# A change to a kernel

A Trainium2 kernel in raw Bass. Each change is traced through the code before it is run; then its result is given, and at the end why.

## The inputs

From the reference program:

~~~python
D_MODEL = 1024
BATCH = 1
SEQ = 512
DEPTH = 2
N_MIXERS = 2
RMS_EPS = 1e-6
ROPE_THETA = 10000.0
NEG_INF = -1e30
N_NSA_LAYERS = (DEPTH + 1) // 2
N_MLA_LAYERS = DEPTH // 2
NSA_HEADS = 16
NSA_HEAD_DIM = D_MODEL // NSA_HEADS
NSA_KV_GROUPS = 4
NSA_HEADS_PER_GROUP = NSA_HEADS // NSA_KV_GROUPS
CMP_LEN = 32
CMP_STRIDE = 16
CMP_CHUNKS = CMP_LEN // CMP_STRIDE
CMP_HIDDEN = 128
SEL_LEN = 64
SEL_RATIO = SEL_LEN // CMP_STRIDE
SEL_TOPK = 16
SEL_FORCE = 1e4
WINDOW = 512
NSA_Q_BLOCK = 64
NSA_Q_DIM = NSA_HEADS * NSA_HEAD_DIM
NSA_KV_DIM = NSA_KV_GROUPS * NSA_HEAD_DIM
NSA_IN_DIM = NSA_Q_DIM + 6 * NSA_KV_DIM + 3 * NSA_HEADS
MLA_HEADS = 8
MLA_NOPE_DIM = 128
MLA_ROPE_DIM = 64
MLA_V_DIM = 128
MLA_Q_LORA = 256
MLA_KV_LORA = 256
MLA_IN_DIM = MLA_Q_LORA + MLA_KV_LORA + MLA_ROPE_DIM
ATTN_Q_BLOCK = 128
MOE_GROUPS = 8
MOE_EXPERTS_PER_GROUP = 8
MOE_EXPERTS = MOE_GROUPS * MOE_EXPERTS_PER_GROUP
MOE_TOP_K = 2
MOE_FF = 256
MOE_BLOCK = 128
~~~

The reference program's inputs, by name, type and shape:

~~~text
x: float32 [1, 512, 1024]
norm_mix: float32 [2, 1024]
norm_ffn: float32 [2, 1024]
nsa_w_in: float32 [1, 1024, 2608]
nsa_cmp_pos: float32 [1, 2, 32, 64]
nsa_cmp_w1: float32 [1, 2, 2048, 128]
nsa_cmp_w2: float32 [1, 2, 128, 64]
nsa_q_norm: float32 [1, 64]
nsa_k_norm: float32 [1, 3, 64]
nsa_w_out: float32 [1, 1024, 1024]
mla_w_in: float32 [1, 1024, 576]
mla_q_lat_norm: float32 [1, 256]
mla_kv_lat_norm: float32 [1, 256]
mla_w_uq: float32 [1, 256, 1536]
mla_w_ukv: float32 [1, 256, 2048]
mla_q_nope_norm: float32 [1, 128]
mla_q_rope_norm: float32 [1, 64]
mla_k_nope_norm: float32 [1, 128]
mla_k_rope_norm: float32 [1, 64]
mla_w_out: float32 [1, 1024, 1024]
moe_w_group: float32 [2, 1024, 8]
moe_b_group: float32 [2, 8]
moe_w_expert: float32 [2, 1024, 64]
moe_b_expert: float32 [2, 64]
moe_w_gate: float32 [2, 64, 1024, 256]
moe_w_up: float32 [2, 64, 1024, 256]
moe_w_down: float32 [2, 64, 256, 1024]
~~~

## The kernel

This version passes the check below. Parts that the changes do not touch are left out, as marked.

~~~python
from contextlib import ExitStack
import numpy as np
import concourse.bass as bass
from concourse import mybir
F32 = mybir.dt.float32
I32 = mybir.dt.int32
BF16 = mybir.dt.bfloat16
F16 = mybir.dt.float16
U32 = mybir.dt.uint32
ALU = mybir.AluOpType
ACT = mybir.ActivationFunctionType
AX = mybir.AxisListType.X
P = 128
D = 1024
S = 512
TILES = S // P
KD = D // P
LAYERS = 2
EPS = 1e-6
NEG = -1e30
GROUPS = 8
PER_GROUP = 8
EXPERTS = GROUPS * PER_GROUP
ROUTER = GROUPS + EXPERTS
TOPK = 2
FF = 256
ROWS = S * TOPK
CHUNKS = ROWS // P
BLOCK = 64
DEAL = 4
SLOTS = 7
RING = 4
EXTRA = RING
# ... lines 34 to 39 stand in the diff
SHARE = 4
NSA_HEADS = KV_GROUPS * SHARE
DH = 64
CMP_LEN = 32
CMP_STRIDE = 16
N_CMP = S // CMP_STRIDE - 1
CMP_SLOTS = 32
CMP_HIDDEN = 128
GROUP_IN = (SHARE + 4) * DH
Q_COLS = SHARE * DH
NORMED = Q_COLS + 2 * DH
UNITS = KV_GROUPS * TILES
PAIRS = NSA_HEADS // 2
PAIR_STEPS = 2 * TILES
ATTEND = PAIRS * PAIR_STEPS
GATES = 3 * NSA_HEADS
HEADS = 8
NOPE = 128
ROPE = 64
QK = NOPE + ROPE
VDIM = 128
LORA = 256
MLA_IN = 2 * LORA + ROPE
MLA_PAIRS = HEADS // 2
MLA_UNITS = MLA_PAIRS * TILES
MLA_STEPS = MLA_PAIRS * TILES
KV_HEAD = NOPE + VDIM
MLA_SCALE = QK ** -0.5
class Chain:
    def __init__(self, engine, semaphore):
        self.engine, self.semaphore, self.count, self.turn = engine, semaphore, 0, None
    def value(self):
        if self.turn is None:
            return self.count
        return self.turn * self.each + self.count
    def __call__(self, instruction):
        self.mark(instruction)
        self.join()
    def enter(self, turn, each):
        self.turn, self.each, self.before = turn, each, self.count
    def leave(self, turns):
        assert self.count - self.before == self.each, (self.count - self.before, self.each)
        self.turn = None
        self.count = self.before + turns * self.each
# ... lines 84 to 88 left out
def build(nc, a, out, stages):
    with ExitStack() as ctx:
# ... lines 91 to 94 left out
        ps = ctx.enter_context(nc.psum_tensor("ps", [P, 8, 512], F32))
        arena = sb("arena", [P, SLOTS * SLOT])
        def places(stage, first, slots=1):
            at = (SHIFT * stage + first) % SLOTS
            assert at + slots <= SLOTS
# ... lines 100 to 354 left out
        x_loaded = [sem(f"x_loaded{t}") for t in range(TILES)]
        consts_ready = sem("consts_ready")
        pool_step = sem("pool_step")
        x_ready = sem("x_ready")
# ... lines 359 to 386 left out
        weights_loaded = [sem(f"weights_loaded{i}") for i in range(SLOTS)]
        down_part_loaded = [sem(f"down_part_loaded{u}") for u in range(PARTED)]
        block_ready = sem("block_ready")
        up_done = sem("up_done")
        silu_done = sem("silu_done")
        hid_done = sem("hid_done")
        hid_turned = sem("hid_turned")
        hidT_ready = sem("hidT_ready")
        down_done = sem("down_done")
        y_ready = sem("y_ready")
# ... lines 397 to 400 left out
        ex = [{n: sem(f"extra{l}_{n}") for n in
               ("loaded", "block", "up", "silu", "hid", "turned", "hidT", "down", "y", "written")}
# ... lines 403 to 409 left out
        FIRST = 2
        SENT = EXPERTS - 2
        SENT_PAIRS = SENT // 2
# ... lines 413 to 420 left out
        PARTS = (1, 1, 1, 1, 1, 3, 2)
# ... lines 422 to 426 left out
        def kept_bank(t):
            return (4, 6, 2, 0)[t]
# ... lines 429 to 448 left out
        def expert_weights(eng, l, e, u):
            w = a["moe_w"][l, e] if isinstance(e, int) else a["moe_w"][l, bass.ds(e, 1)].rearrange("e p n -> (e p) n")
            return eng.dma_start(places(l, u), w)
        block = ctx.enter_context(nc.Block())
        @block.sync
        def _(sp):
            def moe_loads(l):
                done = l * EXPERTS
                x, w = x_of[l], a["moe_w"]
                third = KD * FF
                def part(e, u, first, last):
                    return sp.dma_start(places(l, u)[:, first * third:last * third], w[l, e, :, first * third:last * third])
                if l == 0:
                    sp.wait_ge(unit_done, UNITS)
                    sp.wait_ge(c_scored, KV_GROUPS)
                else:
                    sp.wait_ge(c_done, TILES)
                expert_weights(sp, l, 0, 0).then_inc(weights_loaded[0], 16)
                if l == 0:
                    sp.wait_ge(c_probs, KV_GROUPS)
                else:
                    sp.wait_ge(keys_made, KEYS_STAGED)
                    sp.wait_ge(c_ready, TILES)
                expert_weights(sp, l, EXTRA, EXTRA).then_inc(weights_loaded[EXTRA], 16)
                sp.wait_ge(n_weighed, ATTEND + l * MLA_STEPS)
                for u in range(1, RING):
                    expert_weights(sp, l, u, u).then_inc(weights_loaded[u], 16)
                part(RING + 1, RING + 1, 2, 3).then_inc(weights_loaded[RING + 1], 16)
                part(RING + 2, RING + 2, 0, 1).then_inc(weights_loaded[RING + 2], 16)
                for t in range(TILES):
                    sp.wait_ge(x_ready, TILES * 2 * l + t + 1)
                    if t >= 1:
                        sp.wait_ge(x_kept, 16 * (TILES * l + t))
                    sp.dma_start(x_dram[t * P:(t + 1) * P, :], x[:, t, :]).then_inc(x_kept, 16)
                    if t == 1:
                        sp.wait_ge(first_rows_sent, 32 * (l + 1))
                        part(RING + 1, RING + 1, 0, 1).then_inc(weights_loaded[RING + 1], 16)
                sp.wait_ge(last_rows_sent, 32 * (l + 1))
                sp.wait_ge(logits_done, TILES * (l + 1))
                part(RING + 2, RING + 2, 1, 3).then_inc(weights_loaded[RING + 2], 16)
                part(RING + 1, RING + 1, 1, 2).then_inc(weights_loaded[RING + 1], 16)
                for u in range(PARTED):
                    sp.wait_ge(up_done, done + u + 1)
                    part(SLOTS + u, u, 0, 2).then_inc(weights_loaded[u], 16)
                    sp.wait_ge(down_done, done + u + 1)
                    part(SLOTS + u, u, 2, 3).then_inc(down_part_loaded[u], 16)
# ... lines 495 to 507 stand in the diff
                sp.wait_ge(extra_made, 16 * 2 * (l + 1))
                n = sp.value_load(extra_n[0:1, l:l + 1], min_val=0, max_val=MAX_EXTRA)
                with sp.If(n > 0):
                    sp.wait_ge(down_done, done + SENT)
                    sp.sem_inc(ex[l]["down"], 1)
                    with sp.Fori(0, n) as q:
                        e = sp.value_load(extra_t[0:1, l, 0, bass.ds(q, 1)], min_val=0, max_val=EXPERTS - 1)
                        sp.wait_ge(ex[l]["down"], q + 1)
                        expert_weights(sp, l, e, SHIFT).then_inc(ex[l]["loaded"], 16)
                    sp.wait_ge(ex[l]["down"], n + 1)
                    sp.sem_inc(y_seen, 1)
            mixers = [0]
            def mla_loads():
                sp.wait_ge(down_done, EXPERTS - 4)
                sp.dma_start(w_in, a["mla_w_in"].rearrange("(p k) n -> p k n", k=KD)).then_inc(mla_in_loaded, 16)
                sp.wait_ge(down_done, EXPERTS)
                sp.dma_start(mla_cols[:, :], a["mla_cols"]).then_inc(small_loaded, 16)
                sp.dma_start(mla_turn, a["rope"]).then_inc(small_loaded, 16)
                sp.dma_start(mla_gain, a["mla_gain"].partition_broadcast(P)).then_inc(small_loaded, 16)
                for c in range(CHUNKS):
                    sp.wait_ge(rows_landed[c], 32)
                sp.dma_start(w_uq, a["mla_w_uq"].rearrange("(c p) n -> p c n", p=P)).then_inc(mla_up_loaded, 16)
                sp.dma_start(w_ukv, a["mla_w_ukv"].rearrange("(c p) n -> p c n", p=P)).then_inc(mla_up_loaded, 16)
                sp.wait_ge(qk_taken, UNITS + MLA_UNITS)
                mixers[0] += 1
                sp.dma_start(mla_w_out, a["mla_w_out"]).then_inc(out_loaded, 16)
            def nsa_loads():
                x, hT = x_of[0], hT_of[0]
                sp.dma_start(mix_gain[:, :, :], a["mix_gain"]).then_inc(mix_gain_loaded, 16)
                for j in range(KD // 2):
                    sp.dma_start(hT[:, 2 * j:2 * j + 2, :], a["xT"][:, 2 * j:2 * j + 2, :]).then_inc(opener_loaded[j], 16)
                    if j == 0:
                        sp.dma_start(w_kv[:, 0], a["nsa_w_kv"][:, 0]).then_inc(kv_loaded[0], 16)
                sp.dma_start(w_kv[:, 1], a["nsa_w_kv"][:, 1]).then_inc(kv_loaded[1], 16)
                for t in range(TILES):
                    sp.dma_start(x[:, t, :], a["x"][t * P:(t + 1) * P, :]).then_inc(x_loaded[t], 16)
                sp.dma_start(w_kv[:, 2:KV_GROUPS], a["nsa_w_kv"][:, 2:KV_GROUPS]).then_inc(kv_loaded[2], 16)
                for name, tile in (("nsa_w_gates", w_gates), ("nsa_cmp_pos", kc_T[:, KV_GROUPS, 0:CMP_LEN]),
# ... lines 546 to 556 left out
                for part in range(ROWS // S):
                    sp.dma_start(ys_dram[part * S:(part + 1) * S, :], a["x"]).then_inc(rows_filled, 16)
# ... lines 559 to 562 left out
            for ph in range(PHASES):
                if ph not in stages:
                    continue
# ... lines 566 to 571 left out
            for t in range(TILES):
                sp.wait_ge(x_ready, TILES * (len(stages) - 1) + t + 1)
# ... lines 574 to 576 left out
        def _(pool):
# ... lines 578 to 582 left out
            step(pool.affine_select(out=ident[:, :], in_=ones[:, :], compare_op=ALU.is_equal, fill=0.0,
                                    base=0, pattern=[[-1, P]], channel_multiplier=1))
            step(pool.affine_select(out=below[:, :], in_=ones[:, :], compare_op=ALU.is_gt, fill=0.0,
                                    base=0, pattern=[[1, P]], channel_multiplier=-1))
            step(pool.iota(falling[:, :], pattern=[[-1, 8]], base=8, channel_multiplier=0,
                           allow_small_or_imprecise_dtypes=True))
            step(pool.iota(expert_no[:, :], pattern=[[1, EXPERTS]], base=0, channel_multiplier=0,
                           allow_small_or_imprecise_dtypes=True))
            pool.iota(part_no[:, :], pattern=[[0, 1]], base=0, channel_multiplier=1,
                      allow_small_or_imprecise_dtypes=True).then_inc(consts_ready, 1)
            step(pool.iota(code_no[:, :], pattern=[[-1, EXPERTS]], base=GROUPS * PER_GROUP + PER_GROUP, channel_multiplier=0,
                           allow_small_or_imprecise_dtypes=True))
            step(pool.iota(col_no[:, :], pattern=[[1, P]], base=0, channel_multiplier=0,
                           allow_small_or_imprecise_dtypes=True))
            step(pool.iota(chunk_no[:, :], pattern=[[P, CHUNKS]], base=0, channel_multiplier=0,
                           allow_small_or_imprecise_dtypes=True))
            step(pool.iota(token_no[:, :, :], pattern=[[0, TOPK], [P, TILES]], base=0, channel_multiplier=1,
                           allow_small_or_imprecise_dtypes=True))
            step(pool.memset(tri[:, :], 0.0))
            pool.affine_select(out=tri[:, :], in_=tri[:, :], compare_op=ALU.is_ge, fill=NEG,
                               base=0, pattern=[[-1, P]], channel_multiplier=1).then_inc(consts_ready, 1)
# ... lines 604 to 636 left out
            def moe_moves(l):
                base = l * EXPERTS
# ... lines 639 to 652 left out
                with pool.Fori(0, SENT_PAIRS) as i:
                    for u in range(2):
                        pool.wait_ge(y_ready, i * 2 + (l * SENT + u + 1))
# ... lines 656 to 661 left out
                for u in range(2):
                    pool.wait_ge(y_written[u], 16 * SENT_PAIRS * (l + 1))
                pool.wait_ge(extra_sent, l + 1)
                pool.wait_ge(sent_ready, l + 1)
                pool.wait_ge(block_ready, base + EXPERTS)
# ... lines 667 to 674 left out
            def norm_scales(n):
                for t in range(TILES):
                    pool.wait_ge(ssq_ready, squared(n - 1, t))
                    if n == 3:
                        pool.tensor_scalar(eps_of[:, t:t + 1], ssq[:, t, 0:1], EPS, EPS, ALU.add, ALU.mult).then_inc(rstd_ready, 1)
                        continue
# ... lines 681 to 698 left out
        def _(act):
            norms = [0]
            turns = [0]
            def turned_half(m, t):
                bank = 2 * (t % 2) if m in FFN_TURNS else kept_bank(t)
# ... lines 704 to 706 left out
            def norm_squares(layer=None):
                n, m = norms[0], turns[0]
                norms[0] += 1
                x = x_of[n // 2]
                def square(t):
                    if n == 0:
                        act.wait_ge(x_loaded[t], 16)
                        if t >= 2:
                            act.wait_ge(ssq_ready, t - 1)
                    else:
                        act.wait_ge(x_ready, TILES * n - TILES + t + 1)
# ... lines 718 to 731 left out
                turns[0] += 1
# ... lines 733 to 753 left out
            def moe_act(l):
# ... lines 755 to 759 left out
                base = l * EXPERTS
                def gate(done, u):
                    act.wait_ge(up_done, done + 1)
                    nc.scalar.activation(silu[:, :], ps[:, UP_BANKS[u], 0:P], ACT.Silu).then_inc(silu_done, 1)
                def turn_hidden(done):
                    act.wait_ge(hid_turned, done + 1)
                    nc.scalar.copy(hidT[:, :], ps[:, 1, 0:P]).then_inc(hidT_ready, 1)
# ... lines 767 to 772 left out
                gate(base, 0)
                chunk_half(2)
                turn_hidden(base)
                chunk_half(3)
                chunk_half(4)
                gate(base + 1, 1)
                chunk_half(5)
                turn_hidden(base + 1)
                chunk_half(6)
                chunk_half(7)
                with act.Fori(1, SENT_PAIRS) as i:
                    for u in range(2):
                        done = i * 2 + (base + u)
                        gate(done, u)
                        turn_hidden(done)
                n = act.value_load(extra_n[0:1, l:l + 1], min_val=0, max_val=MAX_EXTRA)
                s = ex[l]
                with act.If(n > 0):
                    for u in range(2):
                        act.wait_ge(y_written[u], 16 * SENT_PAIRS * (l + 1))
                    act.wait_ge(extra_made, 16 * 2 * (l + 1))
                    with act.Fori(0, n) as q:
                        row = act.value_load(extra_t[0:1, l, 1, bass.ds(q, 1)], min_val=0, max_val=ROWS - BLOCK)
                        act.wait_ge(s["up"], q + 1)
# ... lines 797 to 807 left out
                gate(base + SENT, 0)
                turn_hidden(base + SENT)
                act.wait_ge(shares_turned, l + 1)
                act.wait_ge(block_ready, base + EXPERTS)
                nc.scalar.copy(shares_T, ps[:, 4:6, :]).then_inc(shares_ready, 1)
                gate(base + SENT + 1, 1)
                turn_hidden(base + SENT + 1)
            def mla_act():
# ... lines 816 to 821 left out
                for t in range(TILES):
# ... lines 823 to 825 left out
                    for j, (lo, hi) in enumerate(((0, LORA), (LORA, 2 * LORA), (2 * LORA, MLA_IN))):
                        bank = ps[:, kept_bank(t), lo:hi] if j < 2 else ps[:, kept_bank(t) + 1, 0:ROPE]
# ... lines 828 to 890 left out
            def nsa_act():
# ... lines 892 to 910 left out
                def unit_columns(u, part):
                    g, t = u // TILES, u % TILES
                    bank = turn_banks(u)[part]
                    if part == 0:
# ... lines 915 to 997 left out
        def _(pe):
            norms = [0]
            def turn_tile(rows, t):
                pe.wait_ge(x_ready, TILES + t + 1)
                for half in range(2):
                    for k in range(4):
                        last = nc.tensor.transpose(
                            ps[:, kept_bank(t) + half, k * P:(k + 1) * P],
# ... lines 1006 to 1024 left out
                x = x_of[l]
                pe.wait_ge(out_added, l * OUT_PARTS + 2 * t + half + 1)
                if t >= 2:
                    pe.wait_ge(hT_dve if half else hT_act, n * TILES + t - 1)
                for k in range(4):
                    last = nc.tensor.transpose(ps[:, 2 * (t % 2) + half, k * P:(k + 1) * P],
                                               x[:, t, (half * 4 + k) * P:(half * 4 + k + 1) * P], ident[:, :])
                last.then_inc(h_turned, 1)
            def logits(l, n, t, half):
                if half == 0:
                    if t == 0:
                        pe.wait_ge(router_scaled, l + 1)
                    if t >= 2:
                        pe.wait_ge(logits_taken, l * TILES + t - 1)
                pe.wait_ge(hT_dve if half else hT_act, n * TILES + t + 1)
                for k in range(4 * half, 4 * half + 4):
                    last = nc.tensor.matmul(ps[:, 7, t % 2 * ROUTER:(t % 2 + 1) * ROUTER], hT_of[l][:, k, t * P:(t + 1) * P],
                                            w_router[:, k, :], start=(k == 0), stop=(k == KD - 1))
                if half == 1:
                    last.then_inc(logits_done, 1)
            def count_tile(l, t):
                pe.wait_ge(picks_ready, l * TILES + t + 1)
                nc.tensor.matmul(ps[:, 6, t * EXPERTS:(t + 1) * EXPERTS], below[:, :], pick[:, 2, t, :],
                                 start=(t == 0), stop=(t == 0))
                later = TILES - t
                last = nc.tensor.matmul(ps[:, 6, (t + 1) * EXPERTS:(TILES + 1) * EXPERTS].rearrange("p (t e) -> p t e", t=later),
                                        ones[:, :], pick[:, 2, t:t + 1, :].to_broadcast([P, later, EXPERTS]),
                                        start=(t == 0), stop=(t == TILES - 1))
                last.then_inc(counted, 1)
            def keep_busy(n):
                for _ in range(n):
                    nc.tensor.matmul(ps[:, 1, :].rearrange("p (i n) -> p i n", i=4), ident[:, :],
                                     ident[:, :].unsqueeze(1).to_broadcast([P, 4, P]), start=True, stop=True)
            def moe_pe(l):
                pe.wait_ge(hots_ready, l + 1)
                for c in range(TOPK * TILES):
                    last = nc.tensor.matmul(ps[:, 0, 0:CHUNKS], low_hot[:, c, :], high_hot[:, c, :],
                                            start=(c == 0), stop=(c == TOPK * TILES - 1))
                last.then_inc(inverted, 1)
# ... lines 1064 to 1074 stand in the diff
                    nc.tensor.transpose(ps[:, 1, 0:P], hid[:, :], ident[:, :]).then_inc(hid_turned, 1)
# ... lines 1076 to 1082 stand in the diff
                    finish(n, c)
                def turn_chunk(c):
                    pe.wait_ge(rows_landed[c], 32 * l + 16)
                    if c >= 2:
                        pe.wait_ge(xsT_act, l * CHUNKS + c - 1)
                        pe.wait_ge(xsT_dve, l * CHUNKS + c - 1)
                    for k in range(KD):
                        for half in range(2):
                            part = slice(half * BLOCK, (half + 1) * BLOCK)
                            last = nc.tensor.transpose(
                                ps[:, CHUNK_BANK + 2 * (c % 2) + half, :].rearrange("p (n k) -> p k n", k=KD)[:, k, :],
                                xs_in(c)[part].rearrange("p (m k) -> p k m", k=KD)[:, k, :], ident[part, part])
                    last.then_inc(chunk_turned, 1)
                turn_chunk(0)
                turn_chunk(1)
                up(0, 0, 0)
                turn_chunk(2)
                turn_hidden(0)
                turn_chunk(3)
                turn_chunk(4)
                finish(0, 0)
                up(1, 1, 0)
                turn_chunk(5)
                turn_hidden(1)
                turn_chunk(6)
                turn_chunk(7)
                finish(1, 1)
                up(FIRST, FIRST, 0)
                turn = 2 * SLOTS
                turns = (SENT - FIRST) // turn
                with pe.Fori(0, turns) as i:
# ... lines 1114 to 1126 stand in the diff
                with pe.If(n > 0):
                    with pe.Fori(0, n) as q:
                        pe.wait_ge(s["block"], q + 1)
                        pe.wait_ge(s["loaded"], q * 16 + 16)
                        expert(slot(l, SHIFT), x_block[:, 0], UP_BANKS[0]).then_inc(s["up"], 1)
                        pe.wait_ge(s["hid"], q + 1)
                        nc.tensor.transpose(ps[:, 1, 0:P], hid[:, :], ident[:, :]).then_inc(s["turned"], 1)
                        pe.wait_ge(s["hidT"], q + 1)
                        pe.wait_ge(y_ready, (l + 1) * SENT)
                        expert_down(slot(l, SHIFT)).then_inc(s["down"], 1)
                    pe.wait_ge(s["block"], n + 1)
                    pe.sem_inc(y_seen, 1)
                def kept_sums(t, u):
                    if u == 0 and t == 0:
                        pe.wait_ge(shares_ready, l + 1)
                    if t == 0:
                        pe.wait_ge(y_kept, 2 * l + u + 1)
                    for j in range(2):
                        rows = slice(j * BLOCK, (j + 1) * BLOCK)
                        last = nc.tensor.matmul(ps[:, kept_bank(t) + j, :], shares_T[rows, u, t * P:(t + 1) * P], y_sb[rows, u, :],
                                                start=(u == 0), stop=(u == 1))
                    if u == 1:
                        last.then_inc(kept_done, 1)
                n = SENT
                up(n, n, n // SLOTS)
                pe.wait_ge(shares_made, l + 1)
                for u in range(2):
                    for t in range(TILES):
                        last = nc.tensor.transpose(ps[:, 4 + u, t * P:(t + 1) * P], shares_at(l + 1)[:, u, t, :], ident[:, :])
                last.then_inc(shares_turned, 1)
                down(n, n)
                up(n + 1, n + 1, (n + 1) // SLOTS)
                kept_sums(0, 0)
                kept_sums(1, 0)
# ... lines 1161 to 1172 stand in the diff
                mixers[0] += 1
                pe.wait_ge(out_loaded, 16 * (n + 1))
                turn = norms[0]
                norms[0] += 1
                def product(t, half, ks):
                    m = 2 * t + half
                    if m >= OUT_BANKS and ks[0] == 0:
                        pe.wait_ge(out_added, n * OUT_PARTS + m - OUT_BANKS + 1)
                    for k in ks:
                        last = nc.tensor.matmul(ps[:, 4 + m % OUT_BANKS, :], hT_of[layer][:, k, t * P:(t + 1) * P],
                                                w[:, k, half * 512:(half + 1) * 512], start=(k == 0), stop=(k == KD - 1))
                    if ks[-1] == KD - 1:
                        last.then_inc(out_done, 1)
                for t in range(TILES):
                    product(t, 0, range(KD // 2))
                    if t >= 1:
                        turn_sums(layer, turn, t - 1, 1)
                    product(t, 0, range(KD // 2, KD))
                    if t >= 1:
                        logits(layer, turn, t - 1, 0)
                        logits(layer, turn, t - 1, 1)
                    product(t, 1, range(KD // 2))
                    turn_sums(layer, turn, t, 0)
                    product(t, 1, range(KD // 2, KD))
                    if t >= 1:
                        count_tile(layer, t - 1)
                logits(layer, turn, TILES - 1, 0)
                turn_sums(layer, turn, TILES - 1, 1)
                logits(layer, turn, TILES - 1, 1)
                keep_busy(4)
                count_tile(layer, TILES - 1)
                keep_busy(4)
            mixers = [0]
            def mla_pe():
                hT = hT_of[1]
                def turn_latents(t):
                    pe.wait_ge(c_ready, t + 1)
                    for j in range(4):
                        last = nc.tensor.transpose(ps[:, latent_bank(t), j * P:(j + 1) * P], c_rows[:, t % 2, j * P:(j + 1) * P], ident[:, :])
                    last.then_inc(c_turned, 1)
                def latents(t):
                    pe.wait_ge(hT_act, n * TILES + t + 1)
                    pe.wait_ge(hT_dve, n * TILES + t + 1)
                    for k in range(KD):
                        if t == 0:
                            pe.wait_ge(w_in_scaled, k + 1)
                        nc.tensor.matmul(ps[:, kept_bank(t), :], hT[:, k, t * P:(t + 1) * P], w_in[:, k, 0:2 * LORA],
# ... lines 1220 to 1222 left out
                    for k in range(KD):
                        last = nc.tensor.matmul(ps[:, kept_bank(t) + 1, 0:ROPE], hT[:, k, t * P:(t + 1) * P],
# ... lines 1225 to 1230 left out
                def unit_rows(u, part):
                    pair, t = u // TILES, u % TILES
                    bank = mla_bank(u)
                    if part == 0:
# ... lines 1235 to 1337 left out
            def nsa_pe():
# ... lines 1339 to 1382 left out
                def unit_columns(u, part):
                    bank = turn_banks(u)[part]
                    if part == 0:
# ... lines 1386 to 1539 left out
        def _(dve):
            step = Chain(dve, dve_step)
            norms = [0]
            turns = [0]
            def turned_half(m, t):
                bank = 2 * (t % 2) if m in FFN_TURNS else kept_bank(t)
# ... lines 1546 to 1648 left out
            def split_rows(l):
                v = nc.vector
                upto, start = count[:, 1], count[:, 2]
                pos8 = pos[:, :, :].rearrange("p k t -> p (k t)")
                wt8 = wt[:, :, :].rearrange("p k t -> p (k t)")
                step(v.scalar_tensor_tensor(out=kept_end[:, :], in0=start[:, SENT:EXPERTS], scalar=float(BLOCK),
                                            in1=upto[:, SENT:EXPERTS], op0=ALU.add, op1=ALU.min))
                for u in range(2):
                    first = start[:, SENT + u:SENT + u + 1]
                    step.mark(v.tensor_scalar(kept_in[:, u], pos8, kept_end[:, u:u + 1], None, ALU.is_lt))
                    step(v.tensor_scalar(kept_slot[:, u], pos8, first, None, ALU.subtract))
                    step(v.scalar_tensor_tensor(out=kept_in[:, u], in0=kept_slot[:, u], scalar=0.0, in1=kept_in[:, u],
                                                op0=ALU.is_ge, op1=ALU.mult))
                    step(v.scalar_tensor_tensor(out=kept_slot[:, u], in0=kept_slot[:, u], scalar=float(ROWS), in1=kept_in[:, u],
                                                op0=ALU.subtract, op1=ALU.mult))
                    step(v.tensor_scalar(kept_slot[:, u], kept_slot[:, u], float(ROWS), None, ALU.add))
                step(v.tensor_tensor(kept_in[:, 2], kept_in[:, 0], kept_in[:, 1], ALU.add))
                step(v.tensor_tensor(kept_in[:, 0], kept_in[:, 2], wt8, ALU.mult))
                step.mark(v.tensor_tensor(sent_wt[:, :], wt8, kept_in[:, 0], ALU.subtract))
                step(v.scalar_tensor_tensor(out=kept_in[:, 2], in0=kept_in[:, 2], scalar=float(4 * ROWS), in1=pos8,
                                            op0=ALU.mult, op1=ALU.add))
                v.tensor_copy(pos_u[:, :], kept_in[:, 2]).then_inc(sent_ready, 1)
            def spread_shares(l, u):
                v = nc.vector
                hits, shares_of = hits_at(l + 1), shares_at(l + 1)
                wt8 = wt[:, :, :].rearrange("p k t -> p (k t)")
                step(v.tensor_tensor(hits, col_no[:, 0:BLOCK].unsqueeze(1).to_broadcast([P, TOPK * TILES, BLOCK]),
                                     kept_slot[:, u].unsqueeze(2).to_broadcast([P, TOPK * TILES, BLOCK]), ALU.is_equal))
                step(v.tensor_tensor(hits, hits, wt8.unsqueeze(2).to_broadcast([P, TOPK * TILES, BLOCK]), ALU.mult))
                step(v.tensor_tensor(shares_of[:, u].rearrange("p t (j n) -> p t j n", j=2),
                                          hits[:, 0:TILES].unsqueeze(2).to_broadcast([P, TILES, 2, BLOCK]),
                                          hits[:, TILES:2 * TILES].unsqueeze(2).to_broadcast([P, TILES, 2, BLOCK]), ALU.add))
                if u == 1:
                    step.join()
                    v.engine_nop().then_inc(shares_made, 1)
# ... lines 1684 to 1698 left out
            def moe_dve(l):
                route(l)
                base = l * EXPERTS
                def join_hidden(u):
                    nc.vector.tensor_tensor(hid[:, :], silu[:, :], ps[:, UP_BANKS[u], P:2 * P], ALU.mult).then_inc(hid_done, 1)
                def keep_rows(i, u):
                    dve.wait_ge(down_done, i * 2 + (base + u + 1))
                    if l > 0 or not isinstance(i, int) or i > 0:
                        dve.wait_ge(y_written[u], i * 16 + 16 * SENT_PAIRS * l)
                    nc.vector.tensor_copy(row_now[:, u:u + 1], row_of[:, bass.ds(i * 2 + u, 1)])
                    nc.vector.tensor_copy(y_sb[:, u, :], ps[:, 2, :]).then_inc(y_ready, 1)
# ... lines 1710 to 1714 left out
                    rows = xsT[:, 0:BLOCK, :] if isinstance(where, int) else xsT[:, bass.ds(where, BLOCK), :]
                    return nc.vector.tensor_tensor(x_block[:, buffer].rearrange("p (a b) k -> p b a k", b=DEAL),
                                                   rows.rearrange("p (b a) k -> p b a k", b=DEAL),
                                                   moe_gain[:, l, :].unsqueeze(1).unsqueeze(1).to_broadcast([P, DEAL, BLOCK // DEAL, KD]),
                                                   ALU.mult)
                dve.wait_ge(tables_ready, l + 1)
                def chunk_half(c):
                    dve.wait_ge(chunk_turned, l * CHUNKS + c + 1)
                    nc.vector.tensor_copy(xsT[:, c * P + BLOCK:(c + 1) * P, :].rearrange("p n k -> p (n k)"),
                                          ps[:, CHUNK_BANK + 2 * (c % 2) + 1, :]).then_inc(xsT_dve, 1)
                def first_block(n, chunks):
                    dve.wait_ge(xsT_act, l * CHUNKS + chunks)
                    dve.wait_ge(xsT_dve, l * CHUNKS + chunks)
                    if n == 0:
                        deal_block(0, 0).then_inc(block_ready, 1)
                    else:
                        r = dve.value_load(start_i[0:1, l, n:n + 1], min_val=0, max_val=ROWS)
                        deal_block(r, n % 2).then_inc(block_ready, 1)
                chunk_half(0)
                first_block(0, 1)
                chunk_half(1)
                share_weights(l)
                dve.wait_ge(silu_done, base + 1)
                join_hidden(0)
                for c in range(2, 5):
                    chunk_half(c)
                first_block(1, 5)
                keep_rows(0, 0)
                dve.wait_ge(silu_done, base + 2)
                join_hidden(1)
                for c in range(5, CHUNKS):
                    chunk_half(c)
                first_block(2, CHUNKS)
                first_block(3, CHUNKS)
                keep_rows(0, 1)
                with dve.Fori(1, SENT_PAIRS - 1) as i:
                    for u in range(2):
                        dve.wait_ge(silu_done, i * 2 + (base + u + 1))
                        join_hidden(u)
# ... lines 1754 to 1768 stand in the diff
                    for u in range(2):
                        dve.wait_ge(y_written[u], 16 * SENT_PAIRS * (l + 1))
                    dve.wait_ge(extra_made, 16 * 2 * (l + 1))
                    dve.wait_ge(block_ready, base + EXPERTS)
                    with dve.Fori(0, n) as q:
                        r = dve.value_load(extra_t[0:1, l, 1, bass.ds(q, 1)], min_val=0, max_val=ROWS)
                        take_block(r, 0).then_inc(s["block"], 1)
                        dve.wait_ge(s["silu"], q + 1)
                        nc.vector.tensor_tensor(hid[:, :], silu[:, :], ps[:, 0, P:2 * P], ALU.mult).then_inc(s["hid"], 1)
                        dve.wait_ge(s["down"], q + 2)
                        nc.vector.tensor_copy(y_sb[:, 0, :], ps[:, 2, :]).then_inc(s["y"], 1)
                    r = dve.value_load(start_i[0:1, l, SENT:SENT + 1], min_val=0, max_val=ROWS)
                    take_block(r, 0).then_inc(s["block"], 1)
                def keep_here(u):
                    dve.wait_ge(down_done, base + SENT + u + 1)
                    if u == 0:
                        dve.wait_ge(extra_sent, l + 1)
                    dve.wait_ge(y_written[u], 16 * SENT_PAIRS * (l + 1))
                    nc.vector.tensor_copy(y_sb[:, u, :], ps[:, 2, :]).then_inc(y_kept, 1)
                dve.wait_ge(silu_done, base + SENT + 1)
                join_hidden(0)
                keep_here(0)
                x = x_of[l + 1]
# ... lines 1792 to 1836 stand in the diff
                x = x_of[layer]
                n = mixers[0]
                mixers[0] += 1
                norm_no, turn_no = norms[0], turns[0]
                norms[0] += 1
                turns[0] += 1
                for t in range(TILES):
                    if t >= 1:
                        turned_half(turn_no, t - 1)
                        dve.wait_ge(rstd_ready, norm_no * TILES + t)
                    for half in range(2):
                        part = 2 * t + half
                        dve.wait_ge(out_done, n * OUT_PARTS + part + 1)
                        nc.vector.tensor_tensor(x[:, t, half * 512:(half + 1) * 512], x[:, t, half * 512:(half + 1) * 512],
                                                ps[:, 4 + part % OUT_BANKS, :], ALU.add).then_inc(out_added, 1)
                        if half == 0 and t >= 1:
                            pick_tile(layer, t - 1)
                    dve.wait_ge(out_added, n * OUT_PARTS + 2 * t + 2)
                    nc.vector.engine_nop().then_inc(x_ready, 1)
                turned_half(turn_no, TILES - 1)
                dve.wait_ge(rstd_ready, norm_no * TILES + TILES)
                pick_tile(layer, TILES - 1)
            mixers = [0]
            def mla_dve():
                v = nc.vector
                g_lat = mla_gain[:, 0:2 * LORA]
                g_kr = mla_gain[:, 2 * LORA + QK + NOPE:2 * LORA + 2 * QK]
                half = ROPE // 2
                dve.wait_ge(small_loaded, SMALL)
                for t in range(TILES):
                    dve.wait_ge(c_scales, t + 1)
                    for j, (lo, hi) in enumerate(((0, LORA), (LORA, 2 * LORA))):
                        step.mark(v.scalar_tensor_tensor(out=c_rows[:, t % 2, lo:hi], in0=ps[:, kept_bank(t), lo:hi],
                                                         scalar=mean_sq[:, j, t:t + 1], in1=g_lat[:, lo:hi],
                                                         op0=ALU.mult, op1=ALU.mult))
                    step(v.scalar_tensor_tensor(out=kr_one[:, t, :], in0=ps[:, kept_bank(t) + 1, 0:ROPE],
                                                scalar=mean_sq[:, 2, t:t + 1], in1=g_kr, op0=ALU.mult, op1=ALU.mult))
                    v.engine_nop().then_inc(c_ready, 1)
                    if t == 0:
# ... lines 1876 to 2124 left out
def layout(inputs):
    arrays = {}
    for name, value in inputs.items():
# ... lines 2128 to 2140 left out
        elif name in ("moe_w_expert", "moe_b_expert"):
            continue
        elif name == "moe_w_gate":
            down = np.asarray(inputs["moe_w_down"])
# ... lines 2145 to 2147 left out
            w[:, :, :, 2] = down.reshape(LAYERS, EXPERTS, FF // P, P, D).transpose(0, 1, 3, 2, 4).reshape(LAYERS, EXPERTS, P, KD * FF)
            arrays["moe_w"] = w.reshape(LAYERS, EXPERTS, P, 3 * KD * FF)
        elif name in ("moe_w_up", "moe_w_down"):
            continue
# ... lines 2152 to 2170 left out
        elif name == "nsa_k_norm":
            continue
# ... lines 2173 to 2182 left out
        elif name.startswith("mla_"):
            continue
# ... lines 2185 to 2207 left out
~~~

## The check

Each version is built for the chip and then run in the instruction-level simulator with its race detector on. The run must end, and the outputs must be finite and agree with the reference within bounds. A version can fail by a data race, a semaphore race, a deadlock, NaN or inf, wrong values, a read of memory that it has not written, or a refusal by the build. The simulator fills memory that was never written with NaN and refuses most reads of bytes that still belong to an earlier tile. The race detector takes semaphore waits and drains, with what follows from them, as order. Queue order serves between TensorE's matmuls and transposes, except in the row-tile case below; on another engine it does not order a compute instruction's write after an earlier compute instruction's read, whatever the distance. It also counts as data races, when nothing orders them, two engines on one PSUM bank and 32-partition quadrant, reads included; two matmuls from different row tiles of one tiling mode into one bank and quadrant; and two Pool instructions in which different Q7 cores both read or both write the same 16 partitions, the cores being counted from each operand's start partition. A wait on an engine's compute instruction covers its earlier compute instructions. Most reads of SBUF or PSUM bytes last written under another tensor's name are refused, padding included.

## Change 1, to the kernel above

~~~diff
--- before.py
+++ after.py
@@ -34,6 +34,8 @@
 SLOT = 3 * D * FF // P
 SHIFT = 3
 PARTED = 4
+THIRDS_FROM = EXPERTS - 3
+THIRDS = {n % SLOTS: 1 if n == EXPERTS - 1 else 2 for n in range(THIRDS_FROM, EXPERTS)}
 STAGES = 3
 MAX_EXTRA = ROWS // BLOCK
 KV_GROUPS = 4
@@ -495,13 +497,19 @@
                 for u in range(PARTED, SLOTS):
                     sp.wait_ge(down_done, done + u + 1)
                     expert_weights(sp, l, SLOTS + u, u).then_inc(weights_loaded[u], 16)
-                with sp.Fori(2, EXPERTS // SLOTS) as i:
+                with sp.Fori(2, EXPERTS // SLOTS - 1) as i:
                     for u in range(SLOTS):
                         sp.wait_ge(down_done, (i - 1) * SLOTS + (done + u + 1))
                         expert_weights(sp, l, i * SLOTS + u, u).then_inc(weights_loaded[u], 16)
-                for n in range(EXPERTS // SLOTS * SLOTS, EXPERTS):
+                for n in range((EXPERTS // SLOTS - 1) * SLOTS, EXPERTS):
+                    u = n % SLOTS
                     sp.wait_ge(down_done, done + n - SLOTS + 1)
-                    expert_weights(sp, l, n, n % SLOTS).then_inc(weights_loaded[n % SLOTS], 16)
+                    if n < THIRDS_FROM:
+                        expert_weights(sp, l, n, u).then_inc(weights_loaded[u], 16)
+                        continue
+                    part(n, u, 0, 1).then_inc(weights_loaded[u], 16)
+                    part(n, u, 1, 2).then_inc(weights_loaded[u], 16)
+                    part(n, u, 2, 3).then_inc(down_part_loaded[u] if n == EXPERTS - 1 else weights_loaded[u], 16)
                 sp.wait_ge(down_done, done + EXPERTS // SLOTS * SLOTS - SLOTS + 2)
                 for t in range(TILES):
                     sp.dma_start(x_of[l + 1][:, t, :], x_dram[t * P:(t + 1) * P, :]).then_inc(x_loaded[t], 16)
@@ -1064,11 +1072,12 @@
                 keep_busy(6)
                 base = l * EXPERTS
                 def loads(u):
-                    return l * len(range(u, EXPERTS, SLOTS))
+                    return l * (len(range(u, EXPERTS, SLOTS)) + THIRDS.get(u, 0))
                 def up(n, c, turn):
                     u = c % SLOTS
                     pe.wait_ge(block_ready, n + (base + 1))
-                    pe.wait_ge(weights_loaded[u], (turn + (loads(u) + (PARTS[u] - 1) * (l + 1) + 1)) * 16)
+                    thirds = THIRDS[u] if c >= THIRDS_FROM else 0
+                    pe.wait_ge(weights_loaded[u], (turn + (loads(u) + (PARTS[u] - 1) * (l + 1) + thirds + 1)) * 16)
                     expert(slot(l, u), x_block[:, c % 2], UP_BANKS[c % 2]).then_inc(up_done, 1)
                 def turn_hidden(n):
                     pe.wait_ge(hid_done, n + (base + 1))
@@ -1076,7 +1085,8 @@
                 def finish(n, c):
                     pe.wait_ge(hidT_ready, n + (base + 1))
                     if c % SLOTS < PARTED and c >= SLOTS:
-                        pe.wait_ge(down_part_loaded[c % SLOTS], 16 * (l + 1))
+                        parts = 2 * l + 1 + (c == EXPERTS - 1) if c % SLOTS == (EXPERTS - 1) % SLOTS else l + 1
+                        pe.wait_ge(down_part_loaded[c % SLOTS], 16 * parts)
                     expert_down(slot(l, c % SLOTS)).then_inc(down_done, 1)
                 def down(n, c):
                     turn_hidden(n)
@@ -1114,13 +1124,12 @@
                     for c in range(FIRST, FIRST + turn):
                         up(i * turn + (c + 1), c + 1, i * 2 + (c + 1) // SLOTS)
                         down(i * turn + c, c)
-                for n in range(FIRST + turns * turn, SENT - 2):
+                for n in range(FIRST + turns * turn, SENT - 1):
                     up(n + 1, n + 1, (n + 1) // SLOTS)
                     down(n, n)
-                n = SENT - 2
-                down(n, n)
-                up(n + 1, n + 1, (n + 1) // SLOTS)
-                down(n + 1, n + 1)
+                turn_hidden(SENT - 1)
+                pe.wait_ge(y_ready, (l + 1) * SENT - 1)
+                finish(SENT - 1, SENT - 1)
                 s = ex[l]
                 pe.wait_ge(tables_ready, l + 1)
                 n = pe.value_load(extra_n[0:1, l:l + 1], min_val=0, max_val=MAX_EXTRA)
@@ -1161,12 +1170,11 @@
                 down(n + 1, n + 1)
                 kept_sums(0, 1)
                 kept_sums(1, 1)
-                for u in range(2):
-                    kept_sums(2, u)
                 if l + 1 < LAYERS:
                     turn_tile(x_of[1], 0)
-                for u in range(2):
-                    kept_sums(3, u)
+                for t in range(2, TILES):
+                    for u in range(2):
+                        kept_sums(t, u)
             def project_out(w, layer):
                 pe.wait_ge(o_out, PAIRS + layer * MLA_PAIRS)
                 n = mixers[0]
@@ -1754,15 +1762,20 @@
                         r = dve.value_load(start_i[0:1, l, bass.ds(i * 2 + (u + 2), 1)], min_val=0, max_val=ROWS)
                         deal_block(r, u).then_inc(block_ready, 1)
                         keep_rows(i, u)
-                for u in range(2):
-                    dve.wait_ge(silu_done, base + SENT - 2 + u + 1)
-                    join_hidden(u)
+                def kept_block(u):
                     r = dve.value_load(start_i[0:1, l, SENT + u:SENT + u + 1], min_val=0, max_val=ROWS)
                     take_block(r, u).then_inc(block_ready, 1)
-                    if u == 0:
-                        split_rows(l)
-                    spread_shares(l, u)
-                    keep_rows(SENT_PAIRS - 1, u)
+                dve.wait_ge(silu_done, base + SENT - 1)
+                join_hidden(0)
+                kept_block(0)
+                split_rows(l)
+                spread_shares(l, 0)
+                dve.wait_ge(silu_done, base + SENT)
+                join_hidden(1)
+                keep_rows(SENT_PAIRS - 1, 0)
+                kept_block(1)
+                keep_rows(SENT_PAIRS - 1, 1)
+                spread_shares(l, 1)
                 s = ex[l]
                 n = dve.value_load(extra_n[0:1, l:l + 1], min_val=0, max_val=MAX_EXTRA)
                 with dve.If(n > 0):
@@ -1792,45 +1805,43 @@
                 def add_rows(t, k):
                     c = k * TILES + t
                     dve.wait_ge(rows_landed[c], 32 * l + 32)
+                    if k == 0:
+                        dve.wait_ge(x_loaded[t], 16 * (l + 2))
                     added = nc.vector.scalar_tensor_tensor(out=x[:, t, :], in0=y_at(l + 1, c), scalar=sent_wt[:, c:c + 1],
                                                            in1=x[:, t, :], op0=ALU.mult, op1=ALU.add)
-                    if k == 0:
-                        step(added)
-                    else:
-                        added.then_inc(x_ready, 1)
+                    step(added)
                 def add_kept(t):
                     dve.wait_ge(kept_done, l * TILES + t + 1)
-                    dve.wait_ge(x_loaded[t], 16 * (l + 2))
-                    step(nc.vector.tensor_tensor(x[:, t, :], x[:, t, :], ps[:, kept_bank(t):kept_bank(t) + 2, :].rearrange("p b n -> p (b n)"),
-                                                 ALU.add))
+                    nc.vector.tensor_tensor(x[:, t, :], x[:, t, :], ps[:, kept_bank(t):kept_bank(t) + 2, :].rearrange("p b n -> p (b n)"),
+                                            ALU.add).then_inc(x_ready, 1)
                 dve.wait_ge(silu_done, base + SENT + 2)
                 join_hidden(1)
-                keep_here(1)
-                add_kept(0)
                 add_rows(0, 0)
                 add_rows(0, 1)
-                add_kept(1)
+                keep_here(1)
+                add_rows(1, 0)
+                add_kept(0)
                 if l + 1 == LAYERS:
-                    add_rows(1, 0)
                     add_rows(1, 1)
+                    add_kept(1)
                     for t in range(2, TILES):
-                        add_kept(t)
                         add_rows(t, 0)
                         add_rows(t, 1)
+                        add_kept(t)
                     return
                 m = turns[0]
                 norms[0] += 1
                 turns[0] += 1
+                add_rows(1, 1)
                 turned_half(m, 0)
-                add_rows(1, 0)
-                add_rows(1, 1)
-                add_kept(2)
+                add_kept(1)
                 add_rows(2, 0)
                 add_rows(2, 1)
+                add_kept(2)
                 turned_half(m, 1)
-                add_kept(3)
                 add_rows(3, 0)
                 add_rows(3, 1)
+                add_kept(3)
                 for t in range(2, TILES):
                     turned_half(m, t)
             def add_output(layer):
~~~

### Trace

1. Hunks in order.
 - Constants: `THIRDS_FROM` = 61; `THIRDS` = {5: 2, 6: 2, 0: 1}.
 - SP: `Fori(2, 8)`, then n = 56..63 unrolled, with 61, 62 and 63 in three DMAs each. Semaphores `weights_loaded[5]`, `[6]`, `[0]`, `down_part_loaded[0]`.
 - PE `loads`, `up`, `finish`: new wait values on those semaphores.
 - PE tail: up(61) moves ahead of down(60); a `y_ready` wait stands before finish(61).
 - PE end: `turn_tile(x_of[1], 0)` moves ahead of `kept_sums(2, ·)`.
 - DVE tail: `join_hidden(1)` for 61 precedes `keep_rows(30, 0)`; `spread_shares(l, 1)` follows `keep_rows(30, 1)`.
 - DVE end: `add_rows` before `add_kept`; `x_ready` is now incremented by `add_kept`.

2. Are all experts loaded once? The Fori covers i = 2..7, so n = 14..55, and the tail covers 56..63. Waits are `down_done` ≥ done + n − 6: 50 for n = 56, 57 for n = 63. Each covers the down product of expert n − 7, the slot's last reader.

3. Do the counts of `weights_loaded` agree?
 - Slot 0: experts 0, 7, …, 63 are 10 loads, plus one for the second third of 63, since its last third goes elsewhere: 11. `loads(0)` = 11·l. up(63): turn 9 + thirds 1 + 1 = 11.
 - Slot 5: 9 experts, `PARTS[5]` = 3 adds 2, thirds add 2: 13. up(61): 8 + 2 + 2 + 1 = 13. At l = 1: 11 + 8 + 4 + 2 + 1 = 26.
 - Slot 6: 9 + 1 + 2 = 12. up(62): 8 + 1 + 2 + 1 = 12.
 
 The other slots have no entry and keep their counts. Inside the PE Fori c + 1 is at most 16, so `c >= THIRDS_FROM` is false. The DMAs in flight share a semaphore, but the wait asks for the full sum, so no partial count passes it.

4. Does the down third of 63 arrive before its use? `down_part_loaded[0]` gets 2 increments of 16 a layer. `finish` waits for 16·(2l + 1), and for 16·(2l + 2) at c = 63. The part for 63 is issued only after down(56), which follows every earlier slot-0 wait of the layer, so no earlier wait can be met by it. up(63) runs with thirds 0 and 1 present, the split that `part(SLOTS + u, u, 0, 2)` already uses.

5. PE tail. `turns` = 60 // 14 = 4, so the loop starts at 58: up59 down58, up60 down59, up61 down60, then `turn_hidden(61)`, finish(61). Is `UP_BANKS[1]` free for up(61)? It waits for `block_ready` 62, the deal of block 61 at i = 29, u = 1, after `join_hidden` of 59 read that bank. Closed; x_block[1] is dealt by the same instruction.

6. Is `hid` overwritten by join(61) while transpose(60) reads it? The old keep_rows(60) wait no longer lies between. DVE waits for `silu_done` base + 62. ACT's last trip does gate(60), turn_hidden(60), gate(61); turn_hidden(60) waits for `hid_turned` base + 61, which is transpose(60). The wait on Silu(61) covers ACT's earlier work, so transpose(60) is finished. The same chain closes the `silu` buffer: Silu(61) follows `hid_turned`, hence `hid_done` of 60.

7. Bank 2: down(61) overwrites what keep_rows(60) reads. `hid_done` of 61 no longer implies keep_rows(60). The added `pe.wait_ge(y_ready, (l + 1) * SENT - 1)` is 61 at l = 0 and 123 at l = 1, each the increment of keep_rows(60). `hidT` is rewritten only after transpose(61), which follows down(60) in TensorE order; the Trainium skill's TensorE page says matmuls complete in program order.

8. Is there a cycle? keep_rows(60) needs down(60), which PE issues before `turn_hidden(61)`. join(61) needs Silu(61), hence up(61), issued before down(60), and transpose(60), which needs only join(60). up(61) needs weights loaded after `down_done` 55. No cycle. kept_block(0) comes after join(60), and up(60) has read x_block[0]; kept_block(1) comes after Silu(61), so up(61) has read x_block[1].

9. `spread_shares(l, 1)` formerly preceded `y_ready` 62, and so the final `y_written` on which Pool waits. Could Pool's gathers into `y_at(l + 1, c)` now hit `hits_at`? The definitions of both and Pool's lines 667-674 are left out. The shares beside hits were always read by PE transposes after that point, and no printed line puts hits inside y_at. Nothing printed makes a fault. `shares_made` is still incremented after `step.join()`, and PE waits for it before its transposes. The extras branch begins after both spreads, as before.

10. DVE end. `add_rows(t, 0)` now takes `x_loaded[t]` ≥ 16(l + 2) first, so x is present. Both `add_rows` go through `step`, which joins, so `add_kept` reads finished data. `add_kept` increments `x_ready` once per tile, in order 0..3 on both paths. Each tile gets all three terms.

11. Does placing add_rows(0, ·) before keep_here(1) block? It needs gathered rows, whose printed Pool waits are `y_written`, `extra_sent`, `sent_ready` and `block_ready` base + 64, all earlier. Even a hidden wait for down(63) would be satisfiable: join(63) comes before add_rows, and PE's down(63) does not need keep_here(1).

12. PE end. `turn_tile(0)` waits for `x_ready` 5, add_kept(0), which needs `kept_done` 1 from kept_sums(0, 1), already issued. It writes banks 4 and 5, which add_kept(0) has just read. kept_sums(2) writes banks 2 and 3: the `y_kept` 2l + 2 wait in kept_sums(0, 1) covers keep_here(1), the last reader of bank 2. add_kept(2) waits for kept_sums(2, 1), behind turn_tile(0) only; turned_half(m, 0) needs that turn_tile. Row tiles 0 and 64 keep to separate banks.

13. Does turned_half(m, 0) before add_kept(1) free banks 6 and 7 too early? A turn of tile 1 waits for `x_ready` 6, which is add_kept(1), and latents(0) writes 4 and 5. Banks 0 and 1 for tile 3 wait for `x_ready` 8. The order in left-out mla_pe lines cannot be checked, but the printed waits suffice.

14. Weighing: the counts agree and each removed implied order has a replacement. The riskiest new access is down(61) into bank 2, closed by the `y_ready` wait, with join(61) into `hid` next, closed by ACT's turn_hidden(60). The residual doubt is where hits lies. The forecast is a pass.

Verdict before the run: it passes the check (chance of passing: 82 in 100).

### Result

The version passed the check. It also gave the right result on a Trainium2 chip.

## Why change 1 passed

A near version failed with a data race:

~~~text
PsumBankConflict: PSUM bank conflict (core 0): PE WRITE(ps) and the earlier DVE READ(ps) both use PSUM bank 2, partitions 0-31, and nothing orders them: the earlier instruction is DVE instruction #847 and engine PE is only synchronized with DVE instructions through #845.
Prior Instruction I-8306 : DVE TensorCopy out=[dt.float32@sb_y_sb_set:[[1024, 128], [1, 512]]] in=[dt.float32@ps_set+1024:[[4096, 128], [1, 512]]]  update:S[y_ready]++1
[cut]
~~~

From that version to this one:

~~~diff
--- before.py
+++ after.py
@@ -1128,5 +1128,7 @@
                     up(n + 1, n + 1, (n + 1) // SLOTS)
                     down(n, n)
-                down(SENT - 1, SENT - 1)
+                turn_hidden(SENT - 1)
+                pe.wait_ge(y_ready, (l + 1) * SENT - 1)
+                finish(SENT - 1, SENT - 1)
                 s = ex[l]
                 pe.wait_ge(tables_ready, l + 1)
~~~

The change is safest to doubt at PSUM bank 2. `keep_rows(SENT_PAIRS - 1, 0)` copies expert 60's down product out of `ps[:, 2, :]`, and the down product of expert 61 overwrites that bank. Before the change DVE ran that copy ahead of the join for 61, so PE's `hid_done` wait for 61 covered it. Now `join_hidden(1)` comes first, and `hid_done` no longer covers the copy. The added `pe.wait_ge(y_ready, (l + 1) * SENT - 1)` does: it asks for 61, then 123, the increment of exactly that copy.

The near version had only `down(SENT - 1, SENT - 1)` there. Its message names a DVE TensorCopy from `ps_set+1024` (1024 / 512 = bank 2) with `update:S[y_ready]++1`, instruction #847, while PE knows DVE only through #845. The printed order gives join, `row_now` copy, `y_sb` copy, so #845 is likely the join for 61 and #847 the bank-2 copy. The PE write is unnamed, likely the down product of 61.

The deciding rule is the check's, also given by the Trainium skill's PSUM page: two engines on one bank and quadrant need an order between them. By the check, a wait on an engine's compute instruction covers its earlier compute instructions; the message shows that it does not cover a later one.

The trace in hindsight. The forecast was right. Step 7 decided it: it saw that `hid_done` of 61 "no longer implies keep_rows(60)" and matched 61 and 123 to that copy's `y_ready` increment; the near run confirms the hazard. 

The load counts of step 3 recount to 11, 13 and 12 at l = 0, and 26 for slot 5 at l = 1. Step 9, on where `hits_at` and `y_at` lie, step 11's hidden Pool waits and step 13's `mla_pe` order rested on left-out lines. The pass settles these for the checker, and the right result on the chip agrees.

To carry over. When a consumer's copy out of a PSUM bank is moved behind the instruction whose semaphore the next writer waits on, check that the writer has or gains a wait that covers the copy, for example on the copy's own increment or on that of a later compute instruction of its engine, with the exact count in every layer.
